# A change to a kernel

A Trainium2 kernel in raw Bass. Each change is traced through the code before it is run; then its result is given, and at the end why.

## The inputs

From the reference program:

~~~python
D_MODEL = 1024
BATCH = 1
SEQ = 256
DEPTH = 2
N_A_LAYERS = (DEPTH + 1) // 2
N_B_LAYERS = DEPTH // 2
N_DENSE = (DEPTH + 1) // 2
N_MOE = DEPTH // 2
MLA_HEADS = 8
QK_NOPE = 128
QK_ROPE = 64
V_HEAD = 128
Q_LORA = 384
KV_LORA = 256
ROPE_THETA = 10000.0
Q_BLOCK = 128
SWA_HEADS = 16
SWA_KV_HEADS = 2
SWA_HEAD_DIM = 64
WINDOW = 128
BLOCK = 128
REL_BUCKETS = 32
REL_MAX_DIST = 128
D_FF = 2816
N_EXPERTS = 8
TOP_K = 2
D_FF_EXPERT = 3584
EPS = 1e-6
NEG_INF = -1e30
kernel_name = "yoco_mla_swa_sink_t5_moe_trunk"
_drawn_inputs = setup_inputs
def setup_inputs(seed: int = 0) -> dict:
    key = jax.random.key(seed)
    ks = iter(jax.random.split(key, 40))
    f32 = jnp.float32
    def w(shape, fan_in):
        return jax.random.normal(next(ks), shape, f32) * (fan_in ** -0.5)
    def gain(shape):
        return 1.0 + 0.1 * jax.random.normal(next(ks), shape, f32)
    def small(shape, s=0.02):
        return s * jax.random.normal(next(ks), shape, f32)
    x = jax.random.normal(next(ks), (BATCH, SEQ, D_MODEL), f32)
    offset = jax.random.randint(next(ks), (BATCH, 1), 0, 1024, dtype=jnp.int32)
    positions = (offset + jnp.arange(SEQ, dtype=jnp.int32)[None, :]).astype(jnp.int32)
    kvw = SWA_KV_HEADS * SWA_HEAD_DIM
    return {
        "x": x,
        "positions": positions,
        "mla_w_in": w((N_A_LAYERS, D_MODEL, Q_LORA + KV_LORA + QK_ROPE), D_MODEL),
        "mla_g_q": gain((N_A_LAYERS, Q_LORA)),
        "mla_g_kv": gain((N_A_LAYERS, KV_LORA)),
        "mla_w_uq": w((N_A_LAYERS, Q_LORA, MLA_HEADS * (QK_NOPE + QK_ROPE)), Q_LORA),
        "mla_w_ukv": w((N_A_LAYERS, KV_LORA, MLA_HEADS * (QK_NOPE + V_HEAD)), KV_LORA),
        "mla_w_o": w((N_A_LAYERS, MLA_HEADS * V_HEAD, D_MODEL), MLA_HEADS * V_HEAD),
        "kv_g": gain((D_MODEL,)),
        "kv_w": w((D_MODEL, 2 * kvw), D_MODEL),
        "kv_b": small((2 * kvw,)),
        "swa_w_q": w((N_B_LAYERS, D_MODEL, SWA_HEADS * SWA_HEAD_DIM), D_MODEL),
        "swa_b_q": small((N_B_LAYERS, SWA_HEADS * SWA_HEAD_DIM)),
        "swa_sinks": small((N_B_LAYERS, SWA_HEADS), 0.5),
        "swa_w_o": w((N_B_LAYERS, SWA_HEADS * SWA_HEAD_DIM, D_MODEL), SWA_HEADS * SWA_HEAD_DIM),
        "swa_b_o": small((N_B_LAYERS, D_MODEL)),
        "rel_bias": small((REL_BUCKETS, SWA_HEADS), 0.5),
        "g_attn": gain((DEPTH, D_MODEL)),
        "g_ffn": gain((DEPTH, D_MODEL)),
        "ffn_w_gate": w((N_DENSE, D_MODEL, D_FF), D_MODEL),
        "ffn_w_up": w((N_DENSE, D_MODEL, D_FF), D_MODEL),
        "ffn_w_down": w((N_DENSE, D_FF, D_MODEL), D_FF),
        "moe_w_router": w((N_MOE, D_MODEL, N_EXPERTS), D_MODEL),
        "moe_w_gate": w((N_MOE, N_EXPERTS, D_MODEL, D_FF_EXPERT), D_MODEL),
        "moe_w_up": w((N_MOE, N_EXPERTS, D_MODEL, D_FF_EXPERT), D_MODEL),
        "moe_w_down": w((N_MOE, N_EXPERTS, D_FF_EXPERT, D_MODEL), D_FF_EXPERT),
        "g_final": gain((D_MODEL,)),
    }
def setup_inputs(seed=0):
    import zlib
    import numpy as np
    out = dict(_drawn_inputs(seed))
    spreads = {}
    factors = {'swa_b_q': 5.837, 'swa_sinks': 7.107}
    for name, (base, spread) in spreads.items():
        noise = np.random.default_rng([zlib.crc32(name.encode()), seed]).standard_normal(out[name].shape)
        drawn = base * np.exp(spread * noise) if base else spread * noise
        out[name] = __import__('jax').numpy.asarray(drawn.astype(out[name].dtype))
    for name, factor in factors.items():
        out[name] = (out[name] * factor).astype(out[name].dtype)
    return out
~~~

## The kernel

This version passes the check below. Parts that the changes do not touch are left out, as marked.

~~~python
from contextlib import ExitStack
import numpy as np
import concourse.bass as bass
from concourse import mybir
ALU = mybir.AluOpType
# ... lines 6 to 11 stand in the diff
D = 1024
KD = D // P
S = 256
TT = S // P
# ... lines 16 to 21 left out
AH, KVH, HD = 16, 2, 64
G = AH // KVH
# ... lines 24 to 26 left out
DFF = 2816
FC = 512
FCH = (DFF + FC - 1) // FC
# ... lines 30 to 37 stand in the diff
RING = 7
SLOT = 4096
C_ID, C_TRI, C_ONE, C_MLA, C_WIN, C_IOTA = 0, 128, 256, 384, 768, 1024
C_E8 = C_IOTA + SLOTS
# ... lines 42 to 44 left out
C_N = C_MH + TT
V_GA0, V_GF0, V_GA1, V_KVG, V_GQ, V_GKV, V_KVB, V_BQ = 0, 8, 16, 24, 32, 35, 37, 38
V_N = V_BQ + G
# ... lines 48 to 73 left out
class Semaphores:
    def __init__(self, sem):
# ... lines 76 to 90 left out
        self.act_chain = sem("act_chain")
# ... lines 92 to 98 left out
        self.xT_mm = sem("xT_mm")
        self.xT_ready = sem("xT_ready")
# ... lines 101 to 129 left out
        self.h_attn0 = sem("h_attn0")
        self.fgu_mm = sem("fgu_mm")
# ... lines 132 to 138 stand in the diff
        self.onehot_ready = sem("onehot_ready")
        self.bias_mm = sem("bias_mm")
# ... lines 141 to 165 left out
        self.counts_ready = sem("counts_ready")
# ... lines 167 to 172 stand in the diff
        self.y_ready_a = sem("y_ready_a")
        self.y_ready_v = sem("y_ready_v")
        self.y_last = sem("y_last")
# ... lines 176 to 184 left out
def build(nc, x, positions, w_in, g_q, g_kv, w_uq, w_ukv, w_o, kv_g, kv_w, kv_b, swa_w_q, swa_b_q,
# ... lines 186 to 193 stand in the diff
        ring = sb("ring", [P, RING, SLOT])
        h = sb("h", [P, TT, D])
        xn = sb("xn", [P, TT, D])
        xT = sb("xT", [P, KD, S])
        xT2 = sb("xT2", [P, KD, S])
        arena = sb("arena", [P, 12288])
        cst = sb("cst", [P, C_N])
        vecs = sb("vecs", [V_N, P])
        vecT = sb("vecT", [P, V_N])
# ... lines 203 to 211 left out
        slots = sb("slots", [P, TT, ITEMS_MAX + 1])
# ... lines 213 to 215 left out
        ident = cst[:, C_ID:C_ID + P]
        def gcol(base, k):
            return vecT[:, base + k:base + k + 1]
        used = [0]
        def carve(n, pattern=None, **dims):
            v = arena[:, used[0]:used[0] + n]
            used[0] += n
            return v.rearrange(pattern, **dims) if pattern else v
# ... lines 224 to 234 left out
        cosn = carve(TT * 2 * HALF, "p (t n) -> p t n", t=TT)
        ang = carve(6 * TT * HALF, "p (a t n) -> p a t n", a=6, t=TT)
        rtmp = carve(2 * MH * HALF, "p (a n) -> p a n", a=2)
        mstat = carve(MH * 8, "p (k n) -> p k n", k=MH)
# ... lines 239 to 251 stand in the diff
        posk = sb("posk", [P, 64])
        tabs_h = sb("tabs_h", [P, 2, 64])
        tabs = sb("tabs", [P, 64])
        used[0] = 0
        Q_BANK = (0, 5, 5, 5)
        sqT = carve(G * S, "p (k n) -> p k n", k=G)
# ... lines 258 to 265 stand in the diff
        used[0] = 0
        sel = carve(TT * SLOTS, "p (t n) -> p t n", t=TT)
        selg = carve(TT * SLOTS, "p (t n) -> p t n", t=TT)
        sgt = carve(TT * P, "p (t n) -> p t n", t=TT)
        xgT = carve(KD * SLOTS, "p (k n) -> p k n", k=KD)
        hh = carve(2 * FC, "p (a n) -> p a n", a=2)
        sg = carve(2 * FC, "p (a n) -> p a n", a=2)
        upl = carve(2 * FC, "p (a n) -> p a n", a=2)
        hhT = carve(2 * 4 * SLOTS, "p (a j n) -> p a j n", a=2, j=4)
        ysb = carve(D)
        grow = carve(D)
# ... lines 277 to 290 stand in the diff
        stream = [
            ("win_q", win[:, :, 0:QL], KD, QL, s.latq_mm, 2),
            ("win_kv", win[:, :, QL:QL + KVL + ROPE], KD, KVL + ROPE, s.latkv_mm, 2),
# ... lines 294 to 296 left out
            ("wo0", wo[:, :, 0:512], KD, 512, s.wo_mm, 4),
            ("wo1", wo[:, :, 512:1024], KD, 512, s.wo_mm, 4),
# ... lines 299 to 317 stand in the diff
            ("wq1", swq[:, 4:8, :], 4, D, s.sq_mm, 4),
            ("swo0", swo[:, :, 0:512], KD, 512, s.swo_mm, 4),
# ... lines 320 to 337 stand in the diff
        pieces += [("d", ECH - 2), ("d", ECH - 1)]
# ... lines 339 to 355 stand in the diff
            for t, landed in enumerate((s.x_loaded0, s.x_loaded1)):
                sp.dma_start(h[:, t, :], x[0, t * P:(t + 1) * P, :]).then_inc(landed, 16)
# ... lines 358 to 369 left out
            sp.dma_start(cst[:], consts).then_inc(s.consts_loaded, 16)
# ... lines 371 to 386 stand in the diff
                    else:
                        k0, c0 = pieces[m - RING]
                        sp.wait_ge(s.down_mm if k0 == "d" else s.gu_mm, i * ECH + (c0 + 2))
                    if kind == "d":
# ... lines 391 to 397 stand in the diff
            sp.wait_ge(s.counts_ready, 1)
            items = sp.value_load(n_items[0:1, 0:1], min_val=NE, max_val=ITEMS_MAX)
# ... lines 400 to 407 left out
        def _(pool):
# ... lines 409 to 450 left out
        def _(act):
# ... lines 452 to 477 left out
            for n in range(4):
                t, half = n // 2, n % 2
                act.wait_ge(s.ukv_v_mm, n + 1)
                act.copy(v_rows[:, t, half * 512:(half + 1) * 512], ps[:, n, :]).then_inc(s.v_ready, 1)
            for i in range(MH + 1):
# ... lines 483 to 489 left out
                if i >= 1:
                    act.wait_ge(s.pT_mm, i)
# ... lines 492 to 516 stand in the diff
            for t in range(TT):
                act.wait_ge(s.sv_mm, t + 1)
                act.copy(sv[:, t, :], ps[:, 7 if t == 0 else 5, 0:P]).then_inc(s.sv_ready, 1)
# ... lines 520 to 561 left out
            def silu_and_last(i, c, narrow):
                a = c % 2
                act.wait_ge(s.gu_mm, i * ECH + (c + 2))
                act.wait_ge(s.hh_ready, i * (2 * ECH) + (2 * max(c - 1, 0) + 1))
                if narrow:
                    act.activation(sg[0:NARROW, a, :], ps[0:NARROW, 2 * a, :], ACT.Silu).then_inc(s.sg_ready, 1)
# ... lines 568 to 576 stand in the diff
                m = NARROW if narrow else SLOTS
                act.copy(hhT[:, c % 2, :, 0:m], ps[:, 4, 0:4 * SLOTS].rearrange("p (j n) -> p j n", j=4)[:, :, 0:m]).then_inc(s.hhT_ready, 1)
            act.sem_inc(s.sg_ready, 1)
# ... lines 580 to 586 left out
            def act_item(i, narrow):
# ... lines 588 to 595 left out
                act.copy(xgT[:, 4:8, :].rearrange("p k n -> p (k n)"), ps[:, 3, 0:4 * SLOTS]).then_inc(s.xgT_ready_a, 1)
                hhT_evac(i, ECH - 1, narrow)
                act.wait_ge(s.down_mm, i * ECH + (ECH + 1))
# ... lines 599 to 606 stand in the diff
                with act.If(many > 0):
# ... lines 608 to 619 left out
        def _(pe):
# ... lines 621 to 744 left out
            out_product("wo", oT, 0, 1, s.wo_mm)
# ... lines 746 to 787 stand in the diff
                else:
                    pe.wait_ge(s.bias_ready, 2 * r)
                for j in range(2):
                    pe.matmul(ps[:, 7, j * 64:(j + 1) * 64], onehot[:, r % 2, j, P:S], tabs[:], start=True, stop=True)
# ... lines 792 to 819 stand in the diff
                if t == 1:
                    rows_to_T(2, 1, 0)
                pe.wait_ge(s.xT_ready, 10 + 4 * t)
# ... lines 823 to 914 left out
            def gather():
                for k in range(KD):
                    for t in range(TT):
# ... lines 918 to 934 stand in the diff
                piece_here(pe, i, "u", c)
# ... lines 936 to 938 left out
                if c != 1:
                    pe.wait_ge(s.hh_ready, i * (2 * ECH) + (2 * max(c - 1, 0) + 1))
                wg, wu = piece("g", c), piece("u", c)
                for k in range(KD):
                    if narrow:
                        lhs = xgT[:, k, 0:NARROW]
# ... lines 945 to 951 stand in the diff
                if j == 0:
                    pe.wait_ge(s.y_ready_a, i + 1)
                    pe.wait_ge(s.y_ready_v, i + 1)
# ... lines 955 to 969 left out
            def down(i, c, narrow):
# ... lines 971 to 976 left out
                for j in range(4):
                    if narrow:
                        lhs = hhT[:, c % 2, j, 0:NARROW]
                        first, last = c == 0 and j == 0, c == ECH - 1 and j == 3
# ... lines 981 to 988 stand in the diff
            pe.wait_ge(s.sel_ready, 3)
# ... lines 990 to 1018 left out
        def _(dve):
# ... lines 1020 to 1038 left out
            def evac_xT(n, t, off, dst, gain):
                dve.wait_ge(s.xT_mm, 2 * n + t + 1)
                for b in range(2):
                    src = ps[:, off + 2 * t + b, :].rearrange("p (k n) -> p k n", k=4)
                    o = dst[:, 4 * b:4 * b + 4, t * P:(t + 1) * P]
                    if gain is None:
                        dve.tensor_copy(o, src).then_inc(s.xT_ready, 1)
                    else:
                        g = vecT[:, gain + 4 * b:gain + 4 * b + 4].unsqueeze(2).to_broadcast([P, 4, P])
                        dve.tensor_tensor(o, src, g, ALU.mult).then_inc(s.xT_ready, 1)
# ... lines 1049 to 1143 left out
            dve.tensor_tensor(tabs[:].rearrange("p (k g v) -> p k v g", k=4, v=KVH), by_h[0], by_h[1], ALU.subtract).then_inc(s.delta_ready, 1)
            link(dve.tensor_copy(sinks[:].rearrange("p (g v) -> p v g", v=KVH), sinks_h[:].rearrange("p (v g) -> p v g", v=KVH)))
            def add_out(n, mm, done):
                t, half = n // 2, n % 2
# ... lines 1148 to 1161 stand in the diff
                for j in range(2):
                    dve.tensor_scalar(onehot[:, r % 2, j, :], posq[:], posk[:, 2 * r + j:2 * r + j + 1], None, ALU.is_ge).then_inc(s.onehot_ready, 1)
            def bias_out(r):
                dve.wait_ge(s.bias_mm, r + 1)
                for dst, c0, nk, m in ((bias1, 0, 4, C_WIN), (bias0, 128, 2, C_WIN + P)):
                    src = ps[:, 7, c0:c0 + nk * 32].rearrange("p (j k h) -> p j k h", j=2, k=nk)
# ... lines 1168 to 1208 stand in the diff
            def swa_scores(q):
# ... lines 1210 to 1302 left out
            def add_rows(i, j):
                t, half = j // 2, j % 2
# ... lines 1305 to 1307 left out
            def dve_item(i, narrow):
# ... lines 1309 to 1312 left out
                for t in range(TT):
                    dve.tensor_scalar(sel[:, t, :], iota, slots[:, t, bass.ds(i + 1, 1)], None, ALU.is_equal).then_inc(s.sel_ready, 1)
                for c in range(ECH):
                    a = c % 2
                    dve.wait_ge(s.sg_ready, i * (4 * ECH) + (4 * c + 5))
                    dve.wait_ge(s.tr_mm, i * ECH + (max(c - 1, 0) + 1))
# ... lines 1319 to 1326 stand in the diff
                dve.tensor_copy(xgT[:, 0:4, :].rearrange("p k n -> p (k n)"), ps[:, 2, 0:4 * SLOTS]).then_inc(s.xgT_ready_v, 1)
                dve.wait_ge(s.down_mm, i * ECH + (ECH + 1))
# ... lines 1329 to 1336 stand in the diff
                    dve_item(i, False)
# ... lines 1338 to 1346 left out
def kernel(**inputs):
# ... lines 1348 to 1351 left out
    for name in _INS:
        a = np.ascontiguousarray(inputs[name])
        arrays["in_" + name] = a
        args.append(nc.dram_tensor("in_" + name, a.shape, mybir.dt.from_np(a.dtype), kind="ExternalInput").ap())
    arrays["consts"] = constants()
    args.append(nc.dram_tensor("consts", (P, C_N), F32, kind="ExternalInput").ap())
    args.append(nc.dram_tensor("out_0", (1, S, D), F32, kind="ExternalOutput").ap())
# ... lines 1359 to 1361 left out
~~~

## The check

Each version is built for the chip and then run in the instruction-level simulator with its race detector on. The run must end, and the outputs must be finite and agree with the reference within bounds. A version can fail by a data race, a semaphore race, a deadlock, NaN or inf, wrong values, a read of memory that it has not written, or a refusal by the build. The simulator fills memory that was never written with NaN and refuses most reads of bytes that still belong to an earlier tile.

## Change 1, to the kernel above

~~~diff
--- before.py
+++ after.py
@@ -6,6 +6,7 @@
 ACT = mybir.ActivationFunctionType
 AX = mybir.AxisListType
 F32 = mybir.dt.float32
+F32R = mybir.dt.float32r
 I32 = mybir.dt.int32
 U32 = mybir.dt.uint32
 P = 128
@@ -30,8 +31,8 @@
 NE, DFE = 8, 3584
 ECH = DFE // FC
 SLOTS = 96
-SG_N = SLOTS // 32
 NARROW = 64
+REST = SLOTS - NARROW
 SWEEPS = -(-S // SLOTS)
 ITEMS_MAX = NE * SWEEPS
 LASTQ = 256
@@ -132,7 +133,12 @@
         self.fsg_ready = sem("fsg_ready")
         self.fhh_ready = sem("fhh_ready")
         self.ftr_mm = sem("ftr_mm")
-        self.fhhT_ready = sem("fhhT_ready")
+        self.fhhT_hi_ready = sem("fhhT_hi_ready")
+        self.fhhT_lo_ready = sem("fhhT_lo_ready")
+        self.whi_ready = sem("whi_ready")
+        self.wlo_ready = sem("wlo_ready")
+        self.xg_ready = sem("xg_ready")
+        self.xhi_ready = sem("xhi_ready")
         self.fdown_mm = sem("fdown_mm")
         self.fh_added = sem("fh_added")
         self.delta_ready = sem("delta_ready")
@@ -167,6 +173,7 @@
         self.gu_mm = sem("gu_mm")
         self.sg_ready = sem("sg_ready")
         self.hh_ready = sem("hh_ready")
+        self.hh_first = sem("hh_first")
         self.tr_mm = sem("tr_mm")
         self.hhT_ready = sem("hhT_ready")
         self.down_mm = sem("down_mm")
@@ -186,8 +193,12 @@
           swa_sinks, swa_w_o, swa_b_o, rel_bias, g_attn, g_ffn, f_gate, f_up, f_down, w_router,
           e_gate, e_up, e_down, g_final, consts, out):
     with ExitStack() as ctx:
+        at = {}
         def sb(name, shape, dt=F32):
+            at[name] = nc.sbuf_base
             return ctx.enter_context(nc.sbuf_tensor(name, shape, dt))
+        def over(name, shape, under, columns):
+            return nc.alloc_sbuf_tensor_at(name, shape, F32R, offset=at[under] + 4 * columns)
         ps = ctx.enter_context(nc.psum_tensor("ps", [P, 8, 512], F32))
         s = Semaphores(lambda name: ctx.enter_context(nc.semaphore(name)))
         slot_landed = [s.slot0, s.slot1, s.slot2, s.slot3, s.slot4, s.slot5, s.slot6]
@@ -239,13 +250,20 @@
         kT = xn[:].rearrange("p t n -> p (t n)").rearrange("p (k n) -> p k n", k=MH)
         v_rows = xT[:].rearrange("p k n -> p (k n)").rearrange("p (t n) -> p t n", t=TT)
         oT = xT2
-        used[0] = 0
-        fhhT = carve(2 * 4 * S, "p (a j n) -> p a j n", a=2, j=4)
+        used[0] = 2 * 6 * S
+        fhhT_hi = over("fhhT_hi", [P, 6, S], "arena", 0)
+        fhhT_lo = over("fhhT_lo", [P, 6, S], "arena", 6 * S)
+        xT_hi = over("xT_hi", [P, KD, S], "xT", 0)
+        xT_lo = over("xT_lo", [P, KD, S], "xT2", 0)
+        w_hi = over("w_hi", [P, 2, SLOT // 2], "ring", 5 * SLOT)
+        w_lo = over("w_lo", [P, 2, SLOT // 2], "ring", 6 * SLOT)
         fhh = carve(2 * FC, "p (a n) -> p a n", a=2)
         fsg = carve(2 * FC, "p (a n) -> p a n", a=2)
+        BIAS0 = used[0]
         bias0 = carve(AH * P, "p (k n) -> p k n", k=AH)
         bias1 = carve(AH * S, "p (k n) -> p k n", k=AH)
         onehot = carve(2 * 2 * S, "p (a j n) -> p a j n", a=2, j=2)
+        assert used[0] <= 12288
         posq_i = sb("posq_i", [P, S], I32)
         posq = sb("posq", [P, S])
         posk_i = sb("posk_i", [P, 64], I32)
@@ -258,8 +276,8 @@
         skT = carve(S)
         sv = carve(TT * P, "p (t n) -> p t n", t=TT)
         spT = carve(2 * 3 * P, "p (k n) -> p k n", k=2)
-        assert used[0] <= 4096
-        used[0] = 4096 + AH * 3 * P
+        assert used[0] <= BIAS0
+        used[0] = BIAS0 + AH * 3 * P
         sstat = carve(8 * 2 * AH, "p (a b n) -> p a b n", a=8, b=2)
         soT = xT2
         bo_row = xn[:, 0, :]
@@ -277,14 +295,8 @@
         gfin = carve(D)
         assert used[0] <= 12288
         BIAS_ROUNDS = S // 8
-        def bias_rounds(u):
-            return range(min(4 * max(u - 1, 0), BIAS_ROUNDS), min(4 * u, BIAS_ROUNDS))
         def rows_of(w):
             return w.rearrange("(k p) n -> p k n", p=P)
-        def slot_view(n, k):
-            sl = (n + RING_OFF) % RING
-            return lambda cols: ring[:, sl, 0:k * cols].rearrange("p (k n) -> p k n", k=k)
-        RING_OFF = 5
         win, wuq, wukv, wo = (rows_of(w[0]) for w in (w_in, w_uq, w_ukv, w_o))
         fg, fu, fd = (rows_of(w[0]) for w in (f_gate, f_up, f_down))
         kvw, swq, swo = rows_of(kv_w), rows_of(swa_w_q[0]), rows_of(swa_w_o[0])
@@ -299,19 +311,46 @@
         ]
         def f_cols(c):
             return min(FC, DFF - c * FC)
-        def ffn_gu(c):
-            n = f_cols(c)
-            return [("fg%d" % c, fg[:, :, c * FC:c * FC + n], KD, n, s.fgu_mm, 2 * c + 2),
-                    ("fu%d" % c, fu[:, :, c * FC:c * FC + n], KD, n, s.fgu_mm, 2 * c + 2)]
-        downs = [(c, t, half) for c in range(FCH - 2) for t in range(TT) for half in range(2)]
-        downs += [(c, t, half) for t in range(TT) for c in (FCH - 2, FCH - 1) for half in range(2)]
-        def ffn_d(c):
-            last = max(n for n, d in enumerate(downs) if d[0] == c)
-            return [("fd%d" % c, fd[:, 4 * c:4 * c + f_cols(c) // P, :], f_cols(c) // P, D, s.fdown_mm, last + 1)]
-        stream += ffn_gu(0)
-        for c in range(1, FCH):
-            stream += ffn_gu(c) + ffn_d(c - 1)
-        stream += ffn_d(FCH - 1)
+        units = []
+        for c in range(FCH):
+            nk = SLOT // 2 // f_cols(c)
+            for kind in "gu":
+                units += [(kind, c, k0, nk, f_cols(c)) for k0 in range(0, KD, nk)]
+            if c >= 1:
+                units += [("d", c - 1, half, f_cols(c - 1) // P, 512) for half in range(2)]
+        units.append(("d", FCH - 1, 0, f_cols(FCH - 1) // P, D))
+        NU = len(units)
+        def units_of(kind, c):
+            return [q for q, u in enumerate(units) if u[0] == kind and u[1] == c]
+        downs = [(c, t, half, units_of("d", c)[half]) for c in range(FCH - 1) for half in range(2) for t in range(TT)]
+        downs += [(FCH - 1, t, half, NU - 1) for t in range(TT) for half in range(2)]
+        def used_up(q):
+            if units[q][0] == "d":
+                return s.fdown_mm, 1 + max(n for n, d in enumerate(downs) if d[3] == q)
+            return s.fgu_mm, sum(1 for u in units[:q + 1] if u[0] != "d")
+        rows_T_after = {(0, 0): units_of("g", 1)[0], (0, 1): units_of("g", 1)[1]}
+        for c in range(1, FCH - 1):
+            rows_T_after[(c, 0)] = units_of("d", c - 1)[1]
+            rows_T_after[(c, 1)] = units_of("g", c + 1)[0]
+        for t in range(TT):
+            rows_T_after[(FCH - 1, t)] = units_of("d", FCH - 2)[0]
+        def rows_T_of(q):
+            return [ct for ct in rows_T_after if rows_T_after[ct] == q]
+        BIAS_UNIT0 = 1
+        assert BIAS_UNIT0 + BIAS_ROUNDS <= NU
+        def bias_round_of(q):
+            return q - BIAS_UNIT0 if 0 <= q - BIAS_UNIT0 < BIAS_ROUNDS else None
+        def ffn_piece(kind, c):
+            name, n, last = "f%s%d" % (kind, c), f_cols(c), units_of(kind, c)[-1]
+            if kind == "d":
+                return (name, fd[:, 4 * c:4 * c + n // P, :], n // P, D, s.wlo_ready, last + 1)
+            return (name, (fg if kind == "g" else fu)[:, :, c * FC:c * FC + n], KD, n, s.wlo_ready, last + 1)
+        FFN0 = len(stream)
+        for c in range(FCH):
+            stream += [ffn_piece("g", c), ffn_piece("u", c)]
+            if c >= 1:
+                stream.append(ffn_piece("d", c - 1))
+        stream.append(ffn_piece("d", FCH - 1))
         stream += [
             ("kvw", kvw, KD, 256, s.sv_mm, 2),
             ("wq0", swq[:, 0:4, :], 4, D, s.sq_mm, 4),
@@ -320,18 +359,25 @@
             ("swo1", swo[:, :, 512:1024], KD, 512, s.swo_mm, 4),
         ]
         DENSE = len(stream)
-        assert (DENSE + RING_OFF) % RING == 0
         where = {t[0]: n for n, t in enumerate(stream)}
-        def fills(n):
-            v = n + RING_OFF
-            return v // RING + (1 if v % RING >= RING_OFF else 0)
+        slot_of = [5, 6] + [n % 5 for n in range(DENSE - 2)]
+        fill_of = [sum(1 for m in range(n + 1) if slot_of[m] == slot_of[n]) for n in range(DENSE)]
+        expert_slots = [5, 6] + [slot_of[n] for n in range(DENSE - 5, DENSE)]
+        assert sorted(expert_slots) == list(range(RING))
+        def earlier_fill(n, slot):
+            return max([m for m in range(n) if slot_of[m] == slot], default=None)
         def w_of(name):
             n = where[name]
             _, _, k, cols, _, _ = stream[n]
-            return slot_view(n, k)(cols)
+            return ring[:, slot_of[n], 0:k * cols].rearrange("p (k n) -> p k n", k=k)
         def weights_here(eng, name):
             n = where[name]
-            eng.wait_ge(slot_landed[(n + RING_OFF) % RING], 16 * fills(n))
+            eng.wait_ge(slot_landed[slot_of[n]], 16 * fill_of[n])
+        def unit_of_weights(q):
+            kind, c, k0, nk, cols = units[q]
+            w = w_of("f%s%d" % (kind, c))
+            w = w[:, :, k0 * cols:(k0 + 1) * cols] if kind == "d" else w[:, k0:k0 + nk, :]
+            return [w] + [v[:, q % 2, 0:nk * cols].rearrange("p (k n) -> p k n", k=nk) for v in (w_hi, w_lo)]
         pieces = [("g", 0), ("u", 0), ("g", 1), ("u", 1)]
         for c in range(2, ECH):
             pieces += [("g", c), ("u", c), ("d", c - 2)]
@@ -339,17 +385,29 @@
         NP = len(pieces)
         assert NP % RING == 0
         ppos = {p_: m for m, p_ in enumerate(pieces)}
-        base_fill = (DENSE + RING_OFF) // RING
+        dense_fills = [slot_of.count(sl) for sl in range(RING)]
         def piece_here(eng, i, kind, c):
             m = ppos[(kind, c)]
-            extra = 1 if m % RING >= RING_OFF else 0
-            eng.wait_ge(slot_landed[m % RING], i * (16 * NP // RING) + 16 * (base_fill + m // RING + extra))
+            sl = expert_slots[m % RING]
+            eng.wait_ge(slot_landed[sl], i * (16 * NP // RING) + 16 * (dense_fills[sl] + m // RING + 1))
         def piece(kind, c):
-            sl = ppos[(kind, c)] % RING
+            sl = expert_slots[ppos[(kind, c)] % RING]
             return ring[:, sl, :].rearrange("p (k n) -> p k n", k=4 if kind == "d" else KD)
         eg = e_gate[0].rearrange("e (k p) f -> p e k f", p=P)
         eu = e_up[0].rearrange("e (k p) f -> p e k f", p=P)
         ed = e_down[0].rearrange("e (k p) n -> p e k n", p=P)
+        def x_gained(t, b):
+            v = (fsg if t == 0 else fhh)[:, b, :]
+            return v.rearrange("p (k n) -> p k n", k=4)
+        def hidden_T_place(part, c, t):
+            j0 = 0 if c < FCH - 1 else 4
+            return part[:, j0:j0 + f_cols(c) // P, t * P:(t + 1) * P]
+        def hidden_T_rows(part, c):
+            j0 = 0 if c < FCH - 1 else 4
+            return part[:, j0:j0 + f_cols(c) // P, :]
+        def hidden_T_bank(c, t):
+            c0 = 0 if c < FCH - 1 else t * f_cols(c)
+            return ps[:, 4, c0:c0 + f_cols(c)].rearrange("p (j n) -> p j n", n=P)
         block = ctx.enter_context(nc.Block())
         @block.sync
         def _(sp):
@@ -371,16 +429,16 @@
             for dst, src in loads:
                 sp.dma_start(dst, src, allow_slow_non_contiguous=dst.dtype == I32).then_inc(s.smalls_loaded, 16)
             for n, (name, src, k, cols, _, _) in enumerate(stream):
-                if n >= RING:
-                    sp.wait_ge(stream[n - RING][4], stream[n - RING][5])
-                sl = (n + RING_OFF) % RING
-                sp.dma_start(slot_view(n, k)(cols), src).then_inc(slot_landed[sl], 16)
+                old = earlier_fill(n, slot_of[n])
+                if old is not None:
+                    sp.wait_ge(stream[old][4], stream[old][5])
+                sp.dma_start(w_of(name), src).then_inc(slot_landed[slot_of[n]], 16)
             def load_item(i, expert, first):
                 for m, (kind, c) in enumerate(pieces):
                     if m < RING:
                         if first:
-                            old = stream[DENSE - RING + m]
-                            sp.wait_ge(old[4], old[5])
+                            old = earlier_fill(DENSE, expert_slots[m])
+                            sp.wait_ge(*(stream[old][4:6] if m >= 2 else used_up(NU - 1)))
                         else:
                             k0, c0 = pieces[m - RING + NP]
                             sp.wait_ge(s.down_mm if k0 == "d" else s.gu_mm, i * ECH + (c0 + 2 - ECH))
@@ -391,7 +449,7 @@
                         src = ed[:, expert, 4 * c:4 * c + 4, :]
                     else:
                         src = (eg if kind == "g" else eu)[:, expert, :, c * FC:(c + 1) * FC]
-                    sp.dma_start(piece(kind, c), src).then_inc(slot_landed[m % RING], 16)
+                    sp.dma_start(piece(kind, c), src).then_inc(slot_landed[expert_slots[m % RING]], 16)
             load_item(0, 0, True)
             with sp.Fori(1, NE) as i:
                 load_item(i, i, False)
@@ -492,25 +550,38 @@
                     if i >= 3:
                         act.wait_ge(s.pv_mm, i - 2)
                     act.copy(pT[:, (i - 1) % 2, :], ps[:, 4 + (i - 1) % 2, 0:3 * P]).then_inc(s.pT_ready, 1)
+            def w_hi_part(q):
+                w, hi, _ = unit_of_weights(q)
+                weights_here(act, "f%s%d" % units[q][:2])
+                if q >= 2:
+                    act.wait_ge(*used_up(q - 2))
+                act.copy(hi, w).then_inc(s.whi_ready, 1)
+            w_hi_part(0)
+            w_hi_part(1)
             for t in range(TT):
                 act.wait_ge(s.h_attn0, 2 * t + 2)
                 squares(t)
-            for u in range(2 * FCH + 1):
-                if u < 2 * FCH:
-                    n = f_cols(u // 2)
-                    act.wait_ge(s.fgu_mm, u + 1)
-                    if u >= 2:
-                        act.wait_ge(s.fhh_ready, u - 1)
-                    act.activation(fsg[:, u % 2, 0:n], ps[:, 2 * (u % 2), 0:n], ACT.Silu).then_inc(s.fsg_ready, 1)
-                if u >= 1:
-                    c, t, n = (u - 1) // 2, (u - 1) % 2, f_cols((u - 1) // 2)
-                    act.wait_ge(s.ftr_mm, u)
-                    if c >= 2:
-                        act.wait_ge(s.fdown_mm, 4 * (c - 1))
-                    act.copy(fhhT[:, c % 2, 0:n // P, t * P:(t + 1) * P],
-                             ps[:, 4, 0:n].rearrange("p (j n) -> p j n", n=P)).then_inc(s.fhhT_ready, 1)
-            for t in range(TT):
-                act.wait_ge(s.fh_added, 4 * FCH - 4 * (TT - 1 - t))
+                for b in range(2):
+                    act.wait_ge(s.xg_ready, 2 * t + b + 1)
+                    act.copy(xT_hi[:, 4 * b:4 * b + 4, t * P:(t + 1) * P], x_gained(t, b)).then_inc(s.xhi_ready, 1)
+            for q in range(2, NU + 2):
+                if q < NU:
+                    w_hi_part(q)
+                kind, c = units[q - 2][:2]
+                if kind == "g" and q - 2 == units_of("g", c)[-1]:
+                    n = f_cols(c)
+                    act.wait_ge(*used_up(q - 2))
+                    if c >= 1:
+                        act.wait_ge(s.fhh_ready, 2 * c)
+                    for t in range(TT):
+                        act.activation(fsg[:, t, 0:n], ps[:, 2 * t, 0:n], ACT.Silu).then_inc(s.fsg_ready, 1)
+                for c, t in rows_T_of(q - 2):
+                    act.wait_ge(s.ftr_mm, 2 * c + t + 1)
+                    if 1 <= c < FCH - 1:
+                        act.wait_ge(*used_up(units_of("d", c - 1)[-1]))
+                    act.copy(hidden_T_place(fhhT_hi, c, t), hidden_T_bank(c, t)).then_inc(s.fhhT_hi_ready, 1)
+            for t in range(TT):
+                act.wait_ge(s.fh_added, 4 * FCH - 2 * (TT - 1 - t))
                 squares(t)
             act.wait_ge(s.kT_mm, 2)
             act.activation(skT, ps[:, 4, 0:S], ACT.Identity, bias=gcol(V_KVB, 0)).then_inc(s.kT_ready, 1)
@@ -568,9 +639,8 @@
                     act.copy(upl[0:NARROW, a, :], ps[64:64 + NARROW, 2 * a + 1, :]).then_inc(s.sg_ready, 3)
                     return
                 act.activation(sg[0:SLOTS, a, :], ps[0:SLOTS, 2 * a, :], ACT.Silu).then_inc(s.sg_ready, 1)
-                for g in range(SG_N):
-                    src = ps[96:128, 2 * a + g // 2, (g % 2) * LASTQ:(g % 2 + 1) * LASTQ]
-                    act.copy(upl[32 * g:32 * g + 32, a, 0:LASTQ], src).then_inc(s.sg_ready, 1)
+                act.copy(upl[0:NARROW, a, LASTQ:FC], ps[64:64 + NARROW, 2 * a + 1, 0:LASTQ]).then_inc(s.sg_ready, 1)
+                act.copy(upl[NARROW:SLOTS, a, :], ps[SLOTS:P, 2 * a, :]).then_inc(s.sg_ready, 2)
             def hhT_evac(i, c, narrow):
                 act.wait_ge(s.tr_mm, i * ECH + (c + 2))
                 act.wait_ge(s.down_mm, i * ECH + (max(c - 1, 0) + 1))
@@ -599,8 +669,7 @@
                 if narrow:
                     act.copy(ysb[0:NARROW, 0:512], ps[0:NARROW, 5, :]).then_inc(s.y_ready_a, 1)
                     return
-                for g in range(2):
-                    act.copy(ysb[32 * g:32 * g + 32, 768:1024], ps[96:128, 5, g * LASTQ:(g + 1) * LASTQ]).then_inc(s.act_chain, 1)
+                act.copy(ysb[NARROW:SLOTS, 512:1024], ps[SLOTS:P, 5, :]).then_inc(s.act_chain, 1)
                 act.copy(ysb[0:SLOTS, 0:512], ps[0:SLOTS, 5, :]).then_inc(s.y_ready_a, 1)
             with act.Fori(0, items) as i:
                 many = act.value_load(wide[0:1, bass.ds(i, 1)], min_val=0, max_val=1)
@@ -746,42 +815,64 @@
             out_product("wo", oT, 1, 0, s.wo_mm)
             rows_to_T(1, 0, 4)
             out_product("wo", oT, 1, 1, s.wo_mm)
-            def ffn_products(c, t):
-                u, n = 2 * c + t, f_cols(c)
-                if c == 0:
-                    pe.wait_ge(s.xT_ready, 6 + 2 * t)
-                weights_here(pe, "fg%d" % c)
-                weights_here(pe, "fu%d" % c)
-                if u >= 2:
-                    pe.wait_ge(s.fhh_ready, u - 1)
-                rounds = list(bias_rounds(u))
-                for b, name in ((0, "fg%d" % c), (1, "fu%d" % c)):
-                    w = w_of(name)
-                    for k in range(KD):
-                        mm = pe.matmul(ps[:, 2 * t + b, 0:n], xT[:, k, t * P:(t + 1) * P], w[:, k, :], start=(k == 0), stop=(k == KD - 1))
-                        if k % 4 == 2 and rounds:
-                            bias_round(rounds.pop(0))
+            def ffn_passes(out, lhs, rhs_hi, rhs_lo, nk, first, last, t):
+                c = slice(t * P, (t + 1) * P)
+                for k in range(nk):
+                    pe.matmul(out, lhs[0][:, k, c], rhs_hi[:, k, :], start=(first and k == 0), stop=False)
+                    pe.matmul(out, lhs[1][:, k, c], rhs_hi[:, k, :], start=False, stop=False)
+                yield
+                for k in range(nk):
+                    mm = pe.matmul(out, lhs[0][:, k, c], rhs_lo[:, k, :], start=False, stop=(last and k == nk - 1))
+                yield mm
+            def gu_passes(q, t):
+                kind, c, k0, nk, cols = units[q]
+                _, hi, lo = unit_of_weights(q)
+                x = [v[:, k0:k0 + nk, :] for v in (xT_hi, xT_lo)]
+                return ffn_passes(ps[:, 2 * t + (kind == "u"), 0:cols], x, hi, lo, nk, k0 == 0, k0 + nk == KD, t)
+            def gu_unit(q):
+                kind, c, k0, _, _ = units[q]
+                if k0 == 0 and c >= 1:
+                    pe.wait_ge(*((s.fsg_ready, 2 * c) if kind == "g" else (s.fhh_ready, 2 * c)))
+                pe.wait_ge(s.whi_ready, q + 1)
+                passes = [gu_passes(q, t) for t in range(TT)]
+                for p_ in passes:
+                    next(p_)
+                bias_round(bias_round_of(q))
+                pe.wait_ge(s.wlo_ready, q + 1)
+                for p_ in passes:
+                    mm = next(p_)
                 mm.then_inc(s.fgu_mm, 1)
+            def d_unit(q):
+                c, nk = units[q][1], units[q][3]
+                _, hi, lo = unit_of_weights(q)
+                hid = [hidden_T_rows(v, c) for v in (fhhT_hi, fhhT_lo)]
+                pe.wait_ge(s.whi_ready, q + 1)
+                for n, (_, t, half, qd) in enumerate(downs):
+                    if qd != q:
+                        continue
+                    pe.wait_ge(s.fhhT_hi_ready, 2 * c + t + 1)
+                    pe.wait_ge(s.fhhT_lo_ready, 2 * c + t + 1)
+                    if n >= 2:
+                        pe.wait_ge(s.fh_added, n - 1)
+                    h0 = half * 512 if c == FCH - 1 else 0
+                    p_ = ffn_passes(ps[:, 5 + n % 2, :], hid, hi[:, :, h0:h0 + 512], lo[:, :, h0:h0 + 512], nk, True, True, t)
+                    next(p_)
+                    if n == 0 or downs[n - 1][3] != q:
+                        bias_round(bias_round_of(q))
+                        pe.wait_ge(s.wlo_ready, q + 1)
+                    next(p_).then_inc(s.fdown_mm, 1)
             def ffn_T(c, t):
-                u = 2 * c + t
-                pe.wait_ge(s.fhh_ready, u + 1)
-                if u >= 1:
-                    pe.wait_ge(s.fhhT_ready, u)
+                pe.wait_ge(s.fhh_ready, 2 * c + t + 1)
+                if (c, t) not in ((0, 0), (FCH - 1, 1)):
+                    pe.wait_ge(s.fhhT_hi_ready, 2 * c + t)
+                    pe.wait_ge(s.fhhT_lo_ready, 2 * c + t)
+                bank = hidden_T_bank(c, t)
                 for j in range(f_cols(c) // P):
-                    mm = pe.transpose(ps[:, 4, j * P:(j + 1) * P], fhh[:, t, j * P:(j + 1) * P], ident)
+                    mm = pe.transpose(bank[:, j, :], fhh[:, t, j * P:(j + 1) * P], ident)
                 mm.then_inc(s.ftr_mm, 1)
-            def ffn_down(n):
-                c, t, half = downs[n]
-                weights_here(pe, "fd%d" % c)
-                w, nj = w_of("fd%d" % c), f_cols(c) // P
-                pe.wait_ge(s.fhhT_ready, 2 * c + t + 1)
-                if n >= 2:
-                    pe.wait_ge(s.fh_added, n - 1)
-                for j in range(nj):
-                    mm = pe.matmul(ps[:, 5 + n % 2, :], fhhT[:, c % 2, j, t * P:(t + 1) * P], w[:, j, half * 512:(half + 1) * 512],
-                                   start=(j == 0), stop=(j == nj - 1))
-                mm.then_inc(s.fdown_mm, 1)
             def bias_round(r):
+                if r is None:
+                    return
                 pe.wait_ge(s.onehot_ready, 4 * r // 2 + 2)
                 if r == 0:
                     pe.wait_ge(s.delta_ready, 1)
@@ -792,28 +883,26 @@
                     mm = pe.matmul(ps[:, 7, 128 + j * 32:128 + (j + 1) * 32], onehot[0:64, r % 2, j, 0:P], tabs[0:64, 0:32],
                                    start=True, stop=True)
                 mm.then_inc(s.bias_mm, 1)
-            for c in range(FCH):
-                ffn_products(c, 0)
-                if c == 0:
+            pe.wait_ge(s.xT_ready, 6)
+            pe.wait_ge(s.whi_ready, 2)
+            pe.wait_ge(s.wlo_ready, 2)
+            for t in range(TT):
+                if t == 1:
                     rows_to_T(1, 1, 4)
-                if c >= 1:
-                    ffn_T(c - 1, 1)
-                ffn_products(c, 1)
-                ffn_T(c, 0)
-                if 1 <= c < FCH - 1:
-                    for n in range(4 * (c - 1), 4 * c):
-                        ffn_down(n)
-            n0 = 4 * (FCH - 2)
-            for n in range(n0, n0 + 4):
-                ffn_down(n)
-            ffn_T(FCH - 1, 1)
-            ffn_down(n0 + 4)
-            ffn_down(n0 + 5)
+                    pe.wait_ge(s.xT_ready, 8)
+                for q in range(2):
+                    p_ = gu_passes(q, t)
+                    next(p_)
+                    mm = next(p_)
+                    if t == 1:
+                        mm.then_inc(s.fgu_mm, 1)
+            bias_round(bias_round_of(1))
+            for q in range(2, NU):
+                (d_unit if units[q][0] == "d" else gu_unit)(q)
+                for c, t in rows_T_of(q):
+                    ffn_T(c, t)
             rows_to_T(2, 0, 0)
-            ffn_down(n0 + 6)
-            ffn_down(n0 + 7)
             weights_here(pe, "kvw")
-            pe.wait_ge(s.fhhT_ready, 2 * FCH)
             pe.wait_ge(s.biasrows_loaded, 16 * 8)
             w = w_of("kvw")
             for t in range(TT):
@@ -918,17 +1007,13 @@
                         mm = pe.matmul(ps[:, 2 + k // 4, (k % 4) * SLOTS:(k % 4 + 1) * SLOTS], xn[:, t, k * P:(k + 1) * P], sel[:, t, :],
                                        start=(t == 0), stop=(t == TT - 1))
                 mm.then_inc(s.gath_mm, 1)
-            def grouped(bank, stationary, streams, first, last):
-                for g in range(SG_N):
-                    lhs = stationary[:, 32 * g:32 * g + 32]
-                    for b, rhs in enumerate(streams[:-1]):
-                        pe.matmul(ps[32 * g:32 * g + 32, bank + b, 0:rhs.shape[1]], lhs, rhs, start=first, stop=last,
-                                  skip_group_check=True)
-                for g in range(SG_N):
-                    mm = pe.matmul(ps[96:128, bank + g // 2, (g % 2) * LASTQ:(g % 2 + 1) * LASTQ],
-                                   stationary[:, 32 * g:32 * g + 32], streams[-1], start=(first and g % 2 == 0), stop=last,
-                                   skip_group_check=True)
-                return mm
+            def wide_step(bank, slots, left, right, first, last):
+                lo, hi = slots[:, 0:NARROW], slots[:, NARROW:SLOTS]
+                pe.matmul(ps[0:NARROW, bank, :], lo, left, start=first, stop=last)
+                pe.matmul(ps[NARROW:SLOTS, bank, :], hi, left, start=first, stop=last)
+                pe.matmul(ps[SLOTS:P, bank, :], hi, right, start=first, stop=last)
+                pe.matmul(ps[0:NARROW, bank + 1, 0:LASTQ], lo, right[:, 0:LASTQ], start=first, stop=last)
+                return pe.matmul(ps[64:64 + NARROW, bank + 1, 0:LASTQ], lo, right[:, LASTQ:2 * LASTQ], start=first, stop=last)
             def products(i, c, narrow):
                 a = c % 2
                 piece_here(pe, i, "g", c)
@@ -945,7 +1030,7 @@
                         pe.matmul(ps[0:NARROW, 2 * a, :], lhs, wg[:, k, :], start=(k == 0), stop=(k == KD - 1))
                         mm = pe.matmul(ps[64:64 + NARROW, 2 * a + 1, :], lhs, wu[:, k, :], start=(k == 0), stop=(k == KD - 1))
                         continue
-                    mm = grouped(2 * a, xgT[:, k, :], [wg[:, k, :], wu[:, k, 0:LASTQ], wu[:, k, LASTQ:FC]], k == 0, k == KD - 1)
+                    mm = wide_step(2 * a, xgT[:, k, :], wg[:, k, :], wu[:, k, :], k == 0, k == KD - 1)
                 mm.then_inc(s.gu_mm, 1)
             def scatter(i, j):
                 t, half = j // 2, j % 2
@@ -981,8 +1066,8 @@
                         pe.matmul(ps[0:NARROW, 5, :], lhs, w[:, j, 0:512], start=first, stop=last)
                         mm = pe.matmul(ps[64:64 + NARROW, 6, :], lhs, w[:, j, 512:1024], start=first, stop=last)
                         continue
-                    mm = grouped(5, hhT[:, c % 2, j, :], [w[:, j, 0:512], w[:, j, 512:768], w[:, j, 768:1024]],
-                                 c == 0 and j == 0, c == ECH - 1 and j == 3)
+                    mm = wide_step(5, hhT[:, c % 2, j, :], w[:, j, 0:512], w[:, j, 512:1024],
+                                   c == 0 and j == 0, c == ECH - 1 and j == 3)
                 mm.then_inc(s.down_mm, 1)
             for q in (s.gu_mm, s.tr_mm, s.down_mm, s.gath_mm, s.sgt_mm, s.scat_mm):
                 pe.sem_inc(q, 1)
@@ -1148,14 +1233,34 @@
                 dve.wait_ge(mm, n + 1)
                 hv = h[:, t, half * 512:(half + 1) * 512]
                 dve.tensor_tensor(hv, hv, ps[:, n, :], ALU.add).then_inc(done, 1)
+            def w_lo_part(q):
+                w, hi, lo = unit_of_weights(q)
+                weights_here(dve, "f%s%d" % units[q][:2])
+                dve.wait_ge(s.whi_ready, q + 1)
+                if q >= 2:
+                    dve.wait_ge(*used_up(q - 2))
+                dve.tensor_tensor(lo, w, hi.bitcast(F32), ALU.subtract).then_inc(s.wlo_ready, 1)
+            def evac_xT_split(t):
+                dve.wait_ge(s.xT_mm, 2 + t + 1)
+                for b in range(2):
+                    src = ps[:, 4 + 2 * t + b, :].rearrange("p (k n) -> p k n", k=4)
+                    g = vecT[:, V_GF0 + 4 * b:V_GF0 + 4 * b + 4].unsqueeze(2).to_broadcast([P, 4, P])
+                    dve.tensor_tensor(x_gained(t, b), src, g, ALU.mult).then_inc(s.xg_ready, 1)
+                for b in range(2):
+                    part = (slice(None), slice(4 * b, 4 * b + 4), slice(t * P, (t + 1) * P))
+                    dve.wait_ge(s.xg_ready, 2 * t + b + 1)
+                    dve.wait_ge(s.xhi_ready, 2 * t + b + 1)
+                    dve.tensor_tensor(xT_lo[part], x_gained(t, b), xT_hi[part].bitcast(F32), ALU.subtract).then_inc(s.xT_ready, 1)
+            w_lo_part(0)
+            w_lo_part(1)
             add_out(0, s.wo_mm, s.h_attn0)
             add_out(1, s.wo_mm, s.h_attn0)
             norm_rows(0)
             add_out(2, s.wo_mm, s.h_attn0)
-            evac_xT(1, 0, 4, xT, V_GF0)
+            evac_xT_split(0)
             add_out(3, s.wo_mm, s.h_attn0)
             norm_rows(1)
-            evac_xT(1, 1, 4, xT, V_GF0)
+            evac_xT_split(1)
             def onehots(r):
                 if r >= 2:
                     dve.wait_ge(s.bias_mm, r - 1)
@@ -1168,41 +1273,51 @@
                     mask = cst[:, m:m + nk * 64].rearrange("p (k j) -> p j k", k=nk)[:, 2 * r:2 * r + 2, :]
                     o = dst.rearrange("p h (k j) -> p j k h", k=nk)[:, 2 * r:2 * r + 2]
                     dve.tensor_tensor(o, src, mask.unsqueeze(3).to_broadcast([P, 2, nk, AH]), ALU.add).then_inc(s.bias_ready, 1)
-            def ffn_hidden(u):
-                n = f_cols(u // 2)
-                dve.wait_ge(s.fsg_ready, u + 1)
-                if u >= 2:
-                    dve.wait_ge(s.ftr_mm, u - 1)
-                dve.tensor_tensor(fhh[:, u % 2, 0:n], fsg[:, u % 2, 0:n], ps[:, 2 * (u % 2) + 1, 0:n], ALU.mult).then_inc(s.fhh_ready, 1)
+            def ffn_hidden(c, t):
+                n = f_cols(c)
+                dve.wait_ge(s.fsg_ready, 2 * c + t + 1)
+                if c >= 1:
+                    dve.wait_ge(s.ftr_mm, 2 * (c - 1) + t + 1)
+                dve.tensor_tensor(fhh[:, t, 0:n], fsg[:, t, 0:n], ps[:, 2 * t + 1, 0:n], ALU.mult).then_inc(s.fhh_ready, 1)
+            def hidden_T_lo(c, t):
+                dve.wait_ge(s.fhhT_hi_ready, 2 * c + t + 1)
+                dve.tensor_tensor(hidden_T_place(fhhT_lo, c, t), hidden_T_bank(c, t),
+                                  hidden_T_place(fhhT_hi, c, t).bitcast(F32), ALU.subtract).then_inc(s.fhhT_lo_ready, 1)
             def ffn_add(n):
-                c, t, half = downs[n]
+                c, t, half, _ = downs[n]
                 dve.wait_ge(s.fdown_mm, n + 1)
                 hv = h[:, t, half * 512:(half + 1) * 512]
-                before = [m for m in range(n) if downs[m][1:] == (t, half)]
+                before = [m for m in range(n) if downs[m][1:3] == (t, half)]
                 if before:
                     dve.wait_ge(s.fh_added, before[-1] + 1)
                 dve.tensor_tensor(hv, hv, ps[:, 5 + n % 2, :], ALU.add).then_inc(s.fh_added, 1)
-            onehots(0)
-            for u in range(2 * FCH):
-                c = u // 2
-                for r in bias_rounds(u):
-                    if r + 1 < BIAS_ROUNDS:
-                        onehots(r + 1)
-                    bias_out(r)
-                ffn_hidden(u)
-                if u % 2 == 1 and 1 <= c < FCH - 1:
-                    for n in range(4 * (c - 1), 4 * c):
+            for q in range(1, NU):
+                if q >= 2:
+                    w_lo_part(q)
+                if bias_round_of(q) is not None:
+                    onehots(bias_round_of(q))
+                if q >= 2:
+                    kind, c = units[q - 2][:2]
+                    if kind == "u" and q - 2 == units_of("u", c)[-1]:
+                        dve.wait_ge(*used_up(q - 2))
+                        for t in range(TT):
+                            ffn_hidden(c, t)
+                    for c, t in rows_T_of(q - 2):
+                        hidden_T_lo(c, t)
+                if bias_round_of(q - 1) is not None:
+                    bias_out(bias_round_of(q - 1))
+                for n, d in enumerate(downs):
+                    if d[3] == q - 1:
                         ffn_add(n)
-            n0 = 4 * (FCH - 2)
-            for n in range(n0, n0 + 4):
-                ffn_add(n)
+            bias_out(bias_round_of(NU - 1))
+            n0 = 4 * (FCH - 1)
+            ffn_add(n0)
+            ffn_add(n0 + 1)
             norm_rows(0)
-            ffn_add(n0 + 4)
-            ffn_add(n0 + 5)
+            ffn_add(n0 + 2)
+            ffn_add(n0 + 3)
             evac_xT(2, 0, 0, xT2, V_KVG)
             evac_xT(2, 0, 0, xT, V_GA1)
-            ffn_add(n0 + 6)
-            ffn_add(n0 + 7)
             norm_rows(1)
             evac_xT(2, 1, 0, xT2, V_KVG)
             evac_xT(2, 1, 0, xT, V_GA1)
@@ -1319,8 +1434,9 @@
                     if narrow:
                         dve.tensor_tensor(hh[0:NARROW, a, :], sg[0:NARROW, a, :], upl[0:NARROW, a, :], ALU.mult).then_inc(s.hh_ready, 2)
                     else:
-                        dve.tensor_tensor(hh[0:SLOTS, a, 0:LASTQ], sg[0:SLOTS, a, 0:LASTQ], ps[0:SLOTS, 2 * a + 1, 0:LASTQ], ALU.mult).then_inc(s.hh_ready, 1)
-                        dve.tensor_tensor(hh[0:SLOTS, a, LASTQ:FC], sg[0:SLOTS, a, LASTQ:FC], upl[0:SLOTS, a, 0:LASTQ], ALU.mult).then_inc(s.hh_ready, 1)
+                        dve.tensor_tensor(hh[0:NARROW, a, 0:LASTQ], sg[0:NARROW, a, 0:LASTQ], ps[0:NARROW, 2 * a + 1, 0:LASTQ], ALU.mult).then_inc(s.hh_first, 1)
+                        dve.tensor_tensor(hh[0:NARROW, a, LASTQ:FC], sg[0:NARROW, a, LASTQ:FC], upl[0:NARROW, a, LASTQ:FC], ALU.mult).then_inc(s.hh_ready, 1)
+                        dve.tensor_tensor(hh[NARROW:SLOTS, a, :], sg[NARROW:SLOTS, a, :], upl[NARROW:SLOTS, a, :], ALU.mult).then_inc(s.hh_ready, 1)
                     if c < 4:
                         add_rows(i, c)
                 dve.wait_ge(s.gath_mm, i + 3)
@@ -1329,8 +1445,8 @@
                 if narrow:
                     dve.tensor_copy(ysb[0:NARROW, 512:1024], ps[64:64 + NARROW, 6, :]).then_inc(s.y_ready_v, 1)
                 else:
-                    dve.tensor_copy(ysb[64:96, 768:1024], ps[96:128, 6, 0:LASTQ]).then_inc(s.y_last, 1)
-                    dve.tensor_copy(ysb[0:SLOTS, 512:768], ps[0:SLOTS, 6, 0:LASTQ]).then_inc(s.y_ready_v, 1)
+                    dve.tensor_copy(ysb[0:NARROW, 512:768], ps[0:NARROW, 6, 0:LASTQ]).then_inc(s.y_last, 1)
+                    dve.tensor_copy(ysb[0:NARROW, 768:1024], ps[64:64 + NARROW, 6, 0:LASTQ]).then_inc(s.y_ready_v, 1)
             with dve.Fori(0, items) as i:
                 many = dve.value_load(wide[0:1, bass.ds(i, 1)], min_val=0, max_val=1)
                 with dve.If(many > 0):
~~~

### Trace

1. Diff in order.
- Names: `F32R`, `REST`; `SG_N` goes. Semaphores: `fhhT_hi_ready`, `fhhT_lo_ready`, `whi_ready`, `wlo_ready`, `xg_ready`, `xhi_ready`, `hh_first`.
- `over(...)` lays F32R tensors over arena, xT, xT2 and ring slots 5 and 6.
- The arena shifts: `BIAS0`, `fhh`, `fsg`.
- The dense FFN becomes `units`, `downs`, `rows_T_after`; the ring becomes `slot_of`/`fill_of`/`expert_slots`.
- SP follows the new slots. ACT makes hi parts, DVE lo parts, PE three passes per product (banks 0-3, 4, 5-6; bias in 7).
- Expert wide path: `grouped` becomes `wide_step`, with new evacuations.

2. Space. `used[0] = 2*6*256 = 3072`; fhh to 4096, fsg to 5120 = BIAS0, bias0 to 7168, bias1 to 11264, onehot to 12288. The assertion holds with equality. SWA: 2048+256+256+768 = 3328 <= 5120. `w_hi` is 2*2048 = 4096 columns, exactly slot 5; `w_lo` is slot 6. `xT_hi` is 2048 columns, all of xT.

3. Units. c=0: g 0,1; u 2,3. c=1: g 4,5; u 6,7; d0 8,9. c=2: 10..15; c=3: 16..21; c=4: 22..27; c=5 (256 columns, nk=8): g 28, u 29, d4 30,31; last d5 32, with 2*1024 = 2048 columns. NU = 33 and 1+32 <= 33. Round r runs in unit r+1, and the tail `bias_out(bias_round_of(NU - 1))` is round 31.

4. Do the overlays hit live data? `xT_lo` covers oT. The t=0 half is written after `xT_mm` 3, which comes from `rows_to_T(1, 0, 4)`, issued after both t=0 products and (1,0). The Trainium skill's TensorE page says matmuls complete in program order, so those oT columns are free. The t=1 half waits for `xT_mm` 4, after (1,1). `xT_hi` covers v_rows, whose readers precede wo. Slots 5 and 6 held `win_q` and `win_kv`, consumed before attention.

5. x parts. `x_gained(0, b)` is fsg and `x_gained(1, b)` fhh. ACT copies hi at `xg_ready` 2t+b+1; DVE waits for `xhi_ready` 2t+b+1. `xT_ready` goes 4 to 6 to 8, matching PE's waits. Silu first overwrites fsg after `fgu_mm` 2, which needs `xT_ready` 8. Banks 0 and 1 were read by add_out 0 and 1 before 6; banks 2 and 3 before 8. Bank 7 from `rows_to_T(1, 1, 4)` is read before bias round 0.

6. Weight parts. ACT's `w_hi_part(q)` waits for `used_up(q - 2)`. PE finishes unit q-2 only after `wlo_ready` q-1, so DVE too has finished reading that hi half. SP refills on `wlo_ready, last + 1`, after both readers. `used_up` counts one `fgu_mm` per g/u unit, and the opening loop increments only at t == 1: two for units 0 and 1.

7. Deadlock, early. Unit 4 needs fsg_ready 2 (ACT iteration 3), onehot_ready 8 and bias_ready 6 (DVE iteration 4, from unit 3). `ffn_T(0,0)` after unit 4 needs fhh_ready 1: DVE iteration 5, needing only unit 3 and whi 6. `ffn_T(0,1)` after unit 5 needs hi and lo 1, from iterations 6, which need `used_up(4)`.

8. Middle. Unit 9, n=2, needs fh_added 1, and DVE iteration 9 adds unit 8 without anything from unit 9. `ffn_T(1,0)` follows 9 and `ffn_T(1,1)` follows 10, waiting for hi/lo 3 from iterations 11, which need `used_up(9)`. The single fhhT buffer is protected by `used_up(units_of("d", c - 1)[-1])`.

9. Last. `ffn_T(5,0)` and `(5,1)` follow unit 30. fhh_ready 11 and 12 come at DVE iteration 31, which needs unit 29. Unit 32 waits for hi/lo 12 from iterations 32. n=22 waits for fh_added 21, DVE's `ffn_add(n0)`. ACT's squares wait for 22 and 24; adds 20,21 are t=0. No cycle appears.

10. Bank 4 at c=5. `(FCH - 1, 1)` is exempt from the evacuation wait. Columns are 0:256 for t=0 and 256:512 for t=1, so no byte is shared, and `hidden_T_place` uses blocks 4:6, apart from d4's blocks 0:4. But ACT may copy (5,0) at ftr_mm 11 while PE transposes (5,1) into the same bank and quadrants; ACT's copy of (5,1) can likewise meet DVE's `hidden_T_lo(5, 0)`. The Trainium skill's PSUM page counts disjoint columns of one bank and quadrant as a collision. Nothing printed orders these pairs. Whether the check's detector acts on banks here rather than on bytes is not shown. This stays open as the one real suspicion.

11. Removed wait `fhhT_ready, 2 * FCH` before kvw: unit 32 already waits for hi and lo 12, so bank 4 is free. Bank 7 is read by bias_out(31) before the evac that gives xT_ready 10; bank 5 (n=22) before xT_ready 14.

12. Expert slots. 5 and 6 wait for fdown_mm 24; the other five wait for the last dense pieces. Fills: `dense_fills[sl] + m // 7 + 1`, with slot 5 at 1+1 for m=0. That matches.

13. `wide_step`. Bank 2a holds gate rows 0:64, gate rows 64:96 at 64:96, and up rows 64:96 at 96:128. Bank 2a+1 holds up rows 0:64, columns 0:256 at 0:64 and 256:512 at 64:128. Groups lie in separate quadrants, so each start clears only its own bits. ACT fills `upl[0:64, 256:512]` and `upl[64:96]`; sg_ready gains 1+1+2 = 4. hh covers all 96 rows; hh_ready gains 2. The hh_first write precedes both on in-order DVE, as `y_last` does for ysb. The down result maps alike: `ysb[0:96, 0:512]` and `ysb[64:96, 512:1024]` from bank 5, the rest from bank 6.

14. Operands. Each DVE subtract from PSUM has one PSUM input, and SBUF pairs start in one quadrant. Hi/lo splitting in three passes drops only lo*lo, so values should stay close. Widths are 256 or 512.

15. Weighing: semaphores, slots, spaces and values close. The riskiest new access is the bank 4 pair of step 10; its bytes are kept apart by `c0 = 0 if c < FCH - 1 else t * f_cols(c)`, but its bank is not. If the detector acts on banks, a conflict there is met first. The forecast leans to a pass, with that doubt kept in the chance.

Verdict before the run: it passes the check (chance of passing: 60 in 100).

### Result

The version was refused by the build.

~~~text
AssertionError: SBUF tensor w_hi_53 offset=98401 not aligned to 32
  line 1475, in kernel: build(nc, *args)
  line 258, in build: w_hi = over("w_hi", [P, 2, SLOT // 2], "ring", 5 * SLOT)
  line 201, in over: return nc.alloc_sbuf_tensor_at(name, shape, F32R, offset=at[under] + 4 * columns)
~~~

## Trying a fix

The message refuses `w_hi` at offset 98401, which is not a multiple of 32. `over` adds 4 * 5 * 4096 = 81920 to `at["ring"]`, so the recorded start is 16481. The new line `at[name] = nc.sbuf_base` runs before the tensor is allocated and keeps the allocator's unrounded mark. The arena, xT and xT2 overlays stand earlier in the code and were accepted; the tensors up to them have sizes that are multiples of 32 bytes, so `ring` itself very likely starts at the next aligned address, 16512. A repair must record that address, for `w_lo` as well. Rounding in `sb` mends both overlays and any other tensor opened behind an odd size; rounding only inside `over` would leave a wrong address in the table.

~~~diff
--- before.py
+++ after.py
@@ -196,5 +196,5 @@
         at = {}
         def sb(name, shape, dt=F32):
-            at[name] = nc.sbuf_base
+            at[name] = -(-nc.sbuf_base // 32) * 32
             return ctx.enter_context(nc.sbuf_tensor(name, shape, dt))
         def over(name, shape, under, columns):
~~~

`w_hi` moves to 16512 + 81920 = 98432 and `w_lo` to 114816, both multiples of 32 and exactly slots 5 and 6; aligned starts stay as they were. No space or count changes. If the allocator rounded otherwise, `w_lo` could leave its slot, but 64 and 128 give 16512 too. The build stopped early, so the F32R operands, the semaphores and the bank 4 pair of step 10 are still untried; they hold most of the remaining doubt. Chance of passing: 66 in 100.

The patched version failed with a data race.

~~~text
PsumBankConflict: PSUM bank conflict (core 0): Activation READ(ps) and the earlier PE WRITE(ps) both use PSUM bank 4, partitions 0-31, and nothing orders them: the earlier instruction is PE instruction #1213 and engine Activation is only synchronized with PE instructions through #1211. Two engines may not access one 2048-byte PSUM bank within the same 32-partition quadrant at the same time, reads included and whether or not their bytes overlap (here partitions 0-127 on PE and 0-127 on Activation): the bank is one single-ported RAM per partition and the hardware does not arbitrate. On trn2 the NEFF runs to completion and NRT reports TRAINIUM_NC_ERROR_TYPE_PSUM_COLLISION (NRT_EXEC_COMPLETED_WITH_ERR, code 1004), a colliding read can return corrupted data and a colliding Activation or DVE write is mostly dropped; measured for every pairing of a PE write, an Activation read or write and a DVE read or write in one block, clean across quadrants and across banks. Order the two with a semaphore wait, or put them on different banks. (neuron-cc's scheduler fences such pairs, in a pass concours
~~~

### A second try, on top of the first

The run shows the first fault gone: the build passed, and the bank pair doubted in step 10 now shows. An ACT read of bank 4 meets PE write #1213, while ACT is synchronized only through #1211; the message is cut at its end. Transposes reach bank 4 here through `ffn_T`, and only `(FCH - 1, 1)` skips the evacuation waits after an earlier block. Unit 30 is followed by `ffn_T(5, 0)`, then by `ffn_T(5, 1)` at once. ACT copies the first at ftr_mm 11 while PE writes columns 256:512 of the same bank. Separate columns do not separate the RAM. PE must wait for hi 11 and lo 11; that also orders ACT's second copy behind DVE's `hidden_T_lo(5, 0)`, which a wait for hi alone would not.

~~~diff
--- before.py
+++ after.py
@@ -864,5 +864,5 @@
             def ffn_T(c, t):
                 pe.wait_ge(s.fhh_ready, 2 * c + t + 1)
-                if (c, t) not in ((0, 0), (FCH - 1, 1)):
+                if (c, t) != (0, 0):
                     pe.wait_ge(s.fhhT_hi_ready, 2 * c + t)
                     pe.wait_ge(s.fhhT_lo_ready, 2 * c + t)
~~~

The new wait closes all three bank 4 pairs. Its risk is a deadlock: hi 11 and lo 11 come in iteration 32 of ACT and DVE, which need unit 30, bias round 29 and `w_hi_part(32)`, all reachable before PE issues `ffn_T(5, 1)`; `bias_out(30)` comes after lo 11 in DVE. No count changes. Banks 0 to 3 and 5 to 7 look ordered. What remains untried is the later expert path with `wide_step`, and the F32R values. Chance of passing: 80 in 100.

The patched version passed the check.

The run confirms both patches for the check; the patched version was not run on a chip. The rounding cures the first fault, though no message prints where `ring` landed and 32 is written in by hand. The restored waits cure the bank conflict. The hi wait holds PE behind ACT's copy, but alone it would leave DVE's read open. The lo wait holds PE behind DVE's read, and `hidden_T_lo` itself waits for hi 11 before it raises lo to 11, so the lo wait covers ACT's copy as well. They give up the overlap of the last transposes with the evacuation of (5, 0).

## Why change 1 failed

Two rules decide. A tensor placed by `alloc_sbuf_tensor_at` needs an aligned offset, as the build's message states, and a free pointer read before an allocation need not be where that tensor lands, since the allocator may round it up. In the printed code before the change no tensor was placed by offset, so nothing there depended on that pointer.

The bank rule is in the Trainium skill's PSUM page: two engines may not access one bank and quadrant at once, even on disjoint columns. The old `ffn_T` waited for `fhhT_ready` before every block but the first.

On a chip. The build refuses this version, so no program exists and nothing reaches a chip.

The trace in hindsight. Step 2 went wrong. It said "`w_hi` is 2*2048 = 4096 columns, exactly slot 5" after checking the length only, and took the start for granted. No step visited `at[name] = nc.sbuf_base`. The printed order of the two lines in `sb` shows a pointer read before the allocation that may move it, and `ring` is the first tensor made through `sb`. The actual value appears only through the message, but the dependence on an unrounded pointer was readable. Step 15's "spaces ... close" repeats the omission.

Step 10 found the second fault and named two of its three pairs. It missed DVE's `hidden_T_lo(5, 0)`, which reads bank 4 and could meet PE's transposes of (5, 1). The first try's run shows that the check acts on banks and quadrants, not only on bytes, which settles what the step left open. The patched version has no such pair: PE waits for hi 11 and lo 11 before it transposes (5, 1). Once step 10 had found nothing that orders the pairs, the verdict should have leant to a failure.

To carry over. When a change overlays a tensor at a computed SBUF offset, check how the base address was obtained, before or after the allocator placed the tensor, and check the start's alignment as well as the length, for any tensor that may be opened at an unaligned free pointer. Here that was the first one. When a change drops a wait because two blocks use different columns, check that they also use different PSUM banks or quadrants, or that another wait still orders the engines that access them.
